# A change to a kernel

A Trainium2 kernel in Tile. Each change is traced through the code before it is run; then its result is given, and at the end why.

## The inputs

From the reference program:

~~~python
D_MODEL = 2048
BATCH = 1
SEQ = 256
DEPTH = 1
N_MEM = 256
ATT_HEAD_DIM = 128
ATT_WIDTH = D_MODEL // 2
ATT_HEADS = ATT_WIDTH // ATT_HEAD_DIM
MOBA_BLOCK = 256
MOBA_TOPK = 3
Q_CHUNK = 64
SGU_WIDTH = D_MODEL // 2
SGU_CHUNK = 128
SGU_GROUP_DIM = 128
SGU_GROUPS = SGU_WIDTH // SGU_GROUP_DIM
MEM_HEADS = 4
MEM_WIDTH = D_MODEL // 2
MEM_HEAD_DIM = MEM_WIDTH // MEM_HEADS
N_BRANCH = 3
DN_ALPHA = (2 * DEPTH) ** 0.25
DN_BETA = (8 * DEPTH) ** -0.25
LN_EPS = 1e-5
IN_WIDTHS = (ATT_WIDTH, ATT_WIDTH, ATT_WIDTH, ATT_WIDTH,
             SGU_WIDTH, SGU_WIDTH, SGU_WIDTH,
             MEM_WIDTH, MEM_WIDTH,
             N_BRANCH * D_MODEL)
kernel_name = 'moba_gmlp_memxattn_gated_hybrid'
_first_inputs = setup_inputs
_narrow_inputs = setup_inputs
~~~

The reference program's inputs, by name, type and shape:

~~~text
x: float32 [1, 256, 2048]
mem: float32 [1, 256, 2048]
w_in: float32 [2048, 15360]
w_mem_k: float32 [2048, 1024]
w_mem_v: float32 [2048, 1024]
w_s: float32 [8, 128, 128]
b_s: float32 [8, 128]
ln_v_g: float32 [1024]
ln_v_b: float32 [1024]
w_branch_attn: float32 [1024, 2048]
w_branch_sgu: float32 [1024, 2048]
w_branch_mem: float32 [1024, 2048]
w_out: float32 [2048, 2048]
ln_g: float32 [2048]
ln_b: float32 [2048]
~~~

## The kernel

This version passes the check below.

~~~python
from contextlib import ExitStack
import concourse.bass as bass
import concourse.tile as tile
from concourse import mybir
from concourse.masks import make_identity
from concourse._compat import with_exitstack
F32 = mybir.dt.float32
F32R = mybir.dt.float32r
AF = mybir.ActivationFunctionType
ALU = mybir.AluOpType
AX = mybir.AxisListType
P = 128
D = 2048
S = 256
W = 1024
KT = D // P
NH = 8
MH = 4
ALPHA = 2.0 ** 0.25
EPS = 1e-5
MASKED = -3.0e38
@with_exitstack
def decoder_layer(ctx, tc, xT, memT, x_tok, w_vg, w_va, w_mv, w_ug, w_zg, w_za, w_qk, w_mk, w_zc,
                  w_qc, w_gate, w_br, w_o, w_sT, b_s, lnv_g, lnv_b, ln_g, ln_b, out):
    nc = tc.nc
    const = ctx.enter_context(tc.tile_pool(name="const", bufs=1))
    big = ctx.enter_context(tc.tile_pool(name="big", bufs=1))
    wts = ctx.enter_context(tc.tile_pool(name="wts", bufs=1))
    act = ctx.enter_context(tc.tile_pool(name="act", bufs=1))
    work = ctx.enter_context(tc.tile_pool(name="work", bufs=2))
    acc = ctx.enter_context(tc.tile_pool(name="acc", bufs=5, space=bass.MemoryType.PSUM))
    aux = ctx.enter_context(tc.tile_pool(name="aux", bufs=3, space=bass.MemoryType.PSUM))
    def split(hi, lo, v):
        nc.scalar.activation(hi, v, AF.Copy)
        nc.vector.tensor_tensor(lo, v, hi.bitcast(F32), op=ALU.subtract)
    AHEAD_LOAD, AHEAD_SPLIT = 3, 1
    chunks = []
    raw, parts = {}, {}
    ptr = {"load": 0, "split": 0}
    def load_chunk(i):
        t = wts.tile([P, 2, 1024], F32, tag="raw", name=f"raw{i}", bufs=3)
        raw[i] = t
        nc.sync.dma_start(t, chunks[i])
    def split_chunk(i):
        parts[i] = []
        for h in range(2):
            hi = wts.tile([P, 1024], F32R, tag="hi", name=f"hi{i}_{h}", bufs=4)
            lo = wts.tile([P, 1024], F32R, tag="lo", name=f"lo{i}_{h}", bufs=4)
            split(hi, lo, raw[i][:, h])
            parts[i].append((hi, lo))
        del raw[i]
    def feed(i):
        while ptr["load"] < min(len(chunks), i + AHEAD_LOAD + 1):
            load_chunk(ptr["load"])
            ptr["load"] += 1
        while ptr["split"] < min(len(chunks), i + AHEAD_SPLIT + 1):
            split_chunk(ptr["split"])
            ptr["split"] += 1
        return parts.pop(i)
    used = [0]
    def next_chunk():
        i = used[0]
        used[0] += 1
        return feed(i)
    for kp in range(8):
        chunks.append(w_vg[kp])
    for w in (w_ug, w_zg):
        for j in range(8):
            chunks.append(w[j])
    def gates_before(m):
        return range(3) if m == 0 else range(2 * m + 1, min(2 * m + 3, 16))
    def gate_chunks(b):
        for m in range(8):
            for n in gates_before(m):
                chunks.append(w_gate[b * 16 + n])
            chunks.append(w_br[b * 8 + m])
    gate_chunks(1)
    for kp in range(8):
        chunks.append(w_va[kp])
    for j in range(8):
        chunks.append(w_za[j])
    for j in range(16):
        chunks.append(w_qk[j])
    gate_chunks(0)
    for kp in range(8):
        chunks.append(w_mv[kp])
    for w in (w_mk, w_zc, w_qc):
        for j in range(8):
            chunks.append(w[j])
    gate_chunks(2)
    for j in range(16):
        chunks.append(w_o[j])
    chunks = [c.rearrange("p (h f) -> p h f", h=2) for c in chunks]
    pending = []
    def tick():
        for item in list(pending):
            item.pop(0)()
            if not item:
                pending.remove(item)
    def flush():
        while pending:
            tick()
    def new_acc(name):
        return acc.tile([P, 512], F32, tag="acc", name=name)
    def tokens_out(xhl, load_x, name):
        ps = [[new_acc(f"{name}{t}{n}") for n in range(2)] for t in range(2)]
        for kp in range(8):
            if load_x is not None:
                load_x(kp)
            halves = next_chunk()
            for kk in range(2):
                k = 2 * kp + kk
                hi, lo = halves[kk]
                for t in range(2):
                    xh = xhl[:, k, t * P:(t + 1) * P]
                    xl = xhl[:, k, S + t * P:S + (t + 1) * P]
                    for n in range(2):
                        nc.tensor.matmul(ps[t][n], xh, hi[:, n * 512:(n + 1) * 512], start=(k == 0), stop=False)
                    for n in range(2):
                        nc.tensor.matmul(ps[t][n], xh, lo[:, n * 512:(n + 1) * 512], start=False, stop=False)
                    for n in range(2):
                        nc.tensor.matmul(ps[t][n], xl, hi[:, n * 512:(n + 1) * 512], start=False,
                                         stop=(k == KT - 1))
        return ps
    def channels_mm(ps, xhl, k, hi, lo, first, last):
        nc.tensor.matmul(ps, hi, xhl[:, k, :], start=first, stop=False)
        nc.tensor.matmul(ps[:, S:2 * S], lo, xhl[:, k, 0:S], start=False, stop=last)
    def channels_out(xhl, name):
        halves = next_chunk()
        ps = new_acc(name)
        for k in range(KT):
            hi, lo = halves[k // 8]
            c = (k % 8) * P
            channels_mm(ps, xhl, k, hi[:, c:c + P], lo[:, c:c + P], k == 0, k == KT - 1)
        return ps
    def joined(out_ap, ps):
        lo = work.tile([P, S], F32, tag="evlo", name="evlo", bufs=2)
        nc.scalar.activation(lo, ps[:, S:2 * S], AF.Copy)
        nc.vector.tensor_tensor(out_ap, ps[:, 0:S], lo, op=ALU.add)
    def load_split_act(srcT, hl):
        def go(kp):
            t = wts.tile([P, 2, S], F32, tag="xraw", name=f"xraw{kp}", bufs=3)
            nc.scalar.dma_start(t, srcT[:, 2 * kp:2 * kp + 2, :])
            split(hl[:, 2 * kp:2 * kp + 2, 0:S], hl[:, 2 * kp:2 * kp + 2, S:2 * S], t)
        return go
    def rstd_of(mv, n, name):
        v = work.tile([P, n], F32, tag="rs_v", name=f"{name}v")
        r = work.tile([P, n], F32, tag="rs_r", name=f"{name}r")
        t = work.tile([P, n], F32, tag="rs_t", name=f"{name}t")
        nc.vector.tensor_scalar(v, mv[:, :, 1], EPS, None, op0=ALU.add)
        nc.scalar.activation(r, v, AF.Sqrt)
        nc.vector.reciprocal(r, r)
        nc.vector.tensor_tensor(t, r, r, op=ALU.mult)
        nc.vector.tensor_tensor(t, t, v, op=ALU.mult)
        nc.vector.tensor_scalar(t, t, -0.5, 1.5, op0=ALU.mult, op1=ALU.add)
        nc.vector.tensor_tensor(r, r, t, op=ALU.mult)
        return r
    xhl = big.tile([P, KT, 2 * S], F32R, tag="hl", name="xhl", bufs=2)
    vps = tokens_out(xhl, load_split_act(xT, xhl), "vg")
    ident = const.tile([P, P], F32, name="ident")
    make_identity(nc, ident)
    mask = const.tile([P, 384], F32, name="mask")
    nc.gpsimd.memset(mask, 0.0)
    for c0 in (0, 256):
        nc.gpsimd.affine_select(out=mask[:, c0:c0 + P], in_=mask[:, c0:c0 + P], compare_op=ALU.is_ge,
                                fill=MASKED, base=0, pattern=[[-1, P]], channel_multiplier=1)
    lnv = big.tile([P, 2, W], F32, tag="macc", name="lnv")
    nc.gpsimd.dma_start(lnv[:, 0], lnv_g.partition_broadcast(P))
    nc.gpsimd.dma_start(lnv[:, 1], lnv_b.partition_broadcast(P))
    bsw = act.tile([P, 2, W], F32, tag="act8", name="bsw", bufs=3)
    nc.gpsimd.dma_start(bsw[:, 0], b_s.partition_broadcast(P))
    nc.gpsimd.dma_start(bsw[:, 1], w_sT)
    ws_m = bsw[:, 1].rearrange("p (g t) -> p g t", g=NH)
    nc.gpsimd.affine_select(out=ws_m, in_=ws_m, compare_op=ALU.is_ge,
                            fill=0.0, base=0, pattern=[[0, NH], [1, P]], channel_multiplier=-1)
    vg = act.tile([P, 2, W], F32, tag="act8", name="vg", bufs=3)
    vst = work.tile([P, 2, 2, 6], F32, tag="vst", name="vst")
    vmv = work.tile([P, 2, 2], F32, tag="vmv", name="vmv")
    for t in range(2):
        for n in range(2):
            nc.scalar.activation(vg[:, t, n * 512:(n + 1) * 512], vps[t][n], AF.Gelu_apprx_tanh)
            nc.vector.bn_stats(vst[:, t, n], vg[:, t, n * 512:(n + 1) * 512])
        nc.vector.bn_aggr(vmv[:, t], vst[:, t].rearrange("p a b -> p (a b)"))
    vr = rstd_of(vmv, 2, "vg")
    for t in range(2):
        nc.vector.tensor_scalar(vg[:, t], vg[:, t], vmv[:, t, 0:1], vr[:, t:t + 1], op0=ALU.subtract, op1=ALU.mult)
        nc.vector.tensor_tensor(vg[:, t], vg[:, t], lnv[:, 0], op=ALU.mult)
        nc.vector.tensor_tensor(vg[:, t], vg[:, t], lnv[:, 1], op=ALU.add)
    gu = act.tile([P, NH, S], F32, tag="act8", name="gu", bufs=3)
    for j in range(8):
        ps = channels_out(xhl, f"u{j}")
        joined(gu[:, j], ps)
        nc.scalar.activation(gu[:, j], gu[:, j], AF.Gelu_apprx_tanh)
        tick()
    yhl = {}
    def new_y(b):
        yhl[b] = big.tile([P, NH, 2 * S], F32R, tag="y", name=f"yhl{b}")
    def put_y(b, j, y):
        split(yhl[b][:, j, 0:S], yhl[b][:, j, S:2 * S], y)
    new_y(1)
    def sgu_mix(j, z):
        def go():
            ps = aux.tile([P, 2, P], F32, tag="aux", name=f"mix{j}")
            for c in range(2):
                nc.tensor.matmul(ps[:, c], vg[:, c, j * P:(j + 1) * P], ws_m[:, j], start=(c == 0), stop=(c == 1),
                                 skip_group_check=True)
            m = work.tile([P, 2, P], F32, tag="t256", name=f"m{j}", bufs=4)
            nc.vector.tensor_tensor(m, ps, bsw[:, 0, j * P:(j + 1) * P][:, None, :].to_broadcast([P, 2, P]),
                                    op=ALU.add)
            m2 = m.rearrange("p c t -> p (c t)")
            nc.vector.tensor_tensor(m2, m2, gu[:, j], op=ALU.mult)
            nc.vector.tensor_tensor(m2, m2, z, op=ALU.mult)
            put_y(1, j, m2)
        return go
    def silu_tile(xs, j, name, dst=None):
        ps = channels_out(xs, f"{name}{j}")
        z = work.tile([P, S], F32, tag="gate", name=f"{name}z{j}", bufs=4) if dst is None else dst
        joined(z, ps)
        nc.scalar.activation(z, z, AF.Silu)
        return z
    for j in range(8):
        z = silu_tile(xhl, j, "zg")
        tick()
        pending.append([sgu_mix(j, z)])
    macc = big.tile([P, KT, S], F32, tag="macc", name="macc")
    order = {1: 0, 0: 1, 2: 2}
    mhl = [None]
    def gated_branch(b):
        sg = {}
        for m in range(8):
            for n in gates_before(m):
                ps = channels_out(xhl, f"g{b}_{n}")
                g = work.tile([P, S], F32, tag="gate", name=f"sg{b}_{n}", bufs=4)
                joined(g, ps)
                nc.scalar.activation(g, g, AF.Sigmoid)
                sg[n] = g
                tick()
            halves = next_chunk()
            for i in range(2):
                n = 2 * m + i
                hi, lo = halves[i]
                ps = new_acc(f"b{b}_{n}")
                for k in range(8):
                    channels_mm(ps, yhl[b], k, hi[:, k * P:(k + 1) * P], lo[:, k * P:(k + 1) * P], k == 0, k == 7)
                br = work.tile([P, S], F32, tag="t256", name=f"br{b}_{n}", bufs=4)
                joined(br, ps)
                if order[b] == 0:
                    nc.vector.tensor_tensor(macc[:, n], br, sg[n], op=ALU.mult)
                else:
                    nc.vector.tensor_tensor(br, br, sg[n], op=ALU.mult)
                    nc.vector.tensor_tensor(macc[:, n], macc[:, n], br, op=ALU.add)
                if order[b] == 2:
                    split(mhl[0][:, n, 0:S], mhl[0][:, n, S:2 * S], macc[:, n])
    gated_branch(1)
    flush()
    vps = tokens_out(xhl, None, "va")
    va = act.tile([P, 2, W], F32, tag="act8", name="va", bufs=3)
    for t in range(2):
        for n in range(2):
            eng = nc.scalar if n else nc.vector
            dst = va[:, t, n * 512:(n + 1) * 512]
            if n:
                nc.scalar.activation(dst, vps[t][n], AF.Copy)
            else:
                nc.vector.tensor_copy(dst, vps[t][n])
    sza = act.tile([P, NH, S], F32, tag="act8", name="sza", bufs=3)
    for j in range(8):
        silu_tile(xhl, j, "za", sza[:, j])
        tick()
    new_y(0)
    SC = float(P) ** -0.5
    def moba_head(h, q, k):
        st = {}
        def scores():
            ps = aux.tile([P, 384], F32, tag="aux", name=f"s{h}")
            nc.tensor.matmul(ps[:, 0:P], q[:, 0:P], k[:, 0:P], start=True, stop=False, skip_group_check=True)
            nc.tensor.matmul(ps[:, P:384], q[:, P:S], k, start=False, stop=True, skip_group_check=True)
            p = work.tile([P, 384], F32, tag="prob", name=f"p{h}")
            nc.vector.scalar_tensor_tensor(p, ps, SC, mask, op0=ALU.mult, op1=ALU.add)
            mx = work.tile([P, 2], F32, tag="mx", name=f"mx{h}")
            sm = work.tile([P, 2], F32, tag="sm", name=f"sm{h}")
            for i, sl in enumerate((slice(0, P), slice(P, 384))):
                nc.vector.tensor_reduce(mx[:, i:i + 1], p[:, sl], axis=AX.X, op=ALU.max, negate=True)
            for i, sl in enumerate((slice(0, P), slice(P, 384))):
                nc.scalar.activation(p[:, sl], p[:, sl], AF.Exp, bias=mx[:, i:i + 1], scale=1.0,
                                     accum_out=sm[:, i:i + 1])
            nc.vector.reciprocal(sm, sm)
            for i, sl in enumerate((slice(0, P), slice(P, 384))):
                nc.vector.tensor_scalar(p[:, sl], p[:, sl], sm[:, i:i + 1], None, op0=ALU.mult)
            st["p"] = p
        def transposes():
            ps = aux.tile([P, 384], F32, tag="aux", name=f"pt{h}")
            for i in range(3):
                nc.tensor.transpose(ps[:, i * P:(i + 1) * P], st["p"][:, i * P:(i + 1) * P], ident)
            pt = work.tile([P, 384], F32, tag="probT", name=f"ptT{h}")
            nc.scalar.activation(pt, ps, AF.Copy)
            st["pt"] = pt
        def values():
            pt = st["pt"]
            ps = aux.tile([P, S], F32, tag="aux", name=f"o{h}")
            c = slice(h * P, (h + 1) * P)
            nc.tensor.matmul(ps, va[:, 0, c], pt[:, 0:S], start=True, stop=False)
            nc.tensor.matmul(ps[:, P:S], va[:, 1, c], pt[:, S:384], start=False, stop=True)
            y = work.tile([P, S], F32, tag="t256", name=f"ya{h}", bufs=4)
            nc.vector.tensor_tensor(y, ps, sza[:, h], op=ALU.mult)
            put_y(0, h, y)
        return [scores, transposes, values]
    for h in range(8):
        ps = channels_out(xhl, f"q{h}")
        q = work.tile([P, S], F32, tag="qk", name=f"qT{h}", bufs=4)
        joined(q, ps)
        tick()
        ps = channels_out(xhl, f"k{h}")
        k = work.tile([P, S], F32, tag="qk", name=f"kT{h}", bufs=4)
        joined(k, ps)
        tick()
        pending.append(moba_head(h, q, k))
    gated_branch(0)
    flush()
    memhl = big.tile([P, KT, 2 * S], F32R, tag="hl", name="memhl", bufs=2)
    vps = tokens_out(memhl, load_split_act(memT, memhl), "mv")
    mv = act.tile([P, 2, W], F32, tag="act8", name="mv", bufs=3)
    for t in range(2):
        nc.vector.tensor_copy(mv[:, t, 0:512], vps[t][0])
        nc.scalar.activation(mv[:, t, 512:1024], vps[t][1], AF.Copy)
    mk = act.tile([P, NH, S], F32, tag="act8", name="mk", bufs=3)
    for j in range(8):
        ps = channels_out(memhl, f"mk{j}")
        joined(mk[:, j], ps)
        tick()
    szc = act.tile([P, NH, S], F32, tag="act8", name="szc", bufs=3)
    for j in range(8):
        silu_tile(xhl, j, "zc", szc[:, j])
        tick()
    new_y(2)
    MSC = float(2 * P) ** -0.5
    def mem_head(h, q):
        st = {}
        def scores():
            ps = aux.tile([P, 2, S], F32, tag="aux", name=f"ms{h}")
            for t in range(2):
                for kk in range(2):
                    nc.tensor.matmul(ps[:, t], q[kk][:, t * P:(t + 1) * P], mk[:, 2 * h + kk],
                                     start=(t == 0 and kk == 0), stop=(t == 1 and kk == 1), skip_group_check=True)
            mx = work.tile([P, 2], F32, tag="mx", name=f"mmx{h}")
            sm = work.tile([P, 2], F32, tag="sm", name=f"msm{h}")
            nc.vector.tensor_reduce(mx, ps, axis=AX.X, op=ALU.max)
            nc.vector.tensor_scalar(mx, mx, -MSC, None, op0=ALU.mult)
            p = work.tile([P, 2, S], F32, tag="prob", name=f"mp{h}")
            for t in range(2):
                nc.scalar.activation(p[:, t], ps[:, t], AF.Exp, bias=mx[:, t:t + 1], scale=MSC,
                                     accum_out=sm[:, t:t + 1])
            nc.vector.reciprocal(sm, sm)
            for t in range(2):
                nc.vector.tensor_scalar(p[:, t], p[:, t], sm[:, t:t + 1], None, op0=ALU.mult)
            st["p"] = p
        def transposes():
            ps = aux.tile([P, 2, S], F32, tag="aux", name=f"mpt{h}")
            for mi in range(2):
                for t in range(2):
                    nc.tensor.transpose(ps[:, mi, t * P:(t + 1) * P], st["p"][:, t, mi * P:(mi + 1) * P], ident)
            pt = work.tile([P, 2, S], F32, tag="probT", name=f"mptT{h}")
            nc.scalar.activation(pt, ps, AF.Copy)
            st["pt"] = pt
        def values():
            pt = st["pt"]
            ps = aux.tile([P, 2, S], F32, tag="aux", name=f"mo{h}")
            for dt in range(2):
                c = slice((2 * h + dt) * P, (2 * h + dt + 1) * P)
                for mi in range(2):
                    nc.tensor.matmul(ps[:, dt], mv[:, mi, c], pt[:, mi], start=(dt == 0 and mi == 0),
                                     stop=(dt == 1 and mi == 1), skip_group_check=True)
            for dt in range(2):
                y = work.tile([P, S], F32, tag="t256", name=f"yc{h}_{dt}", bufs=4)
                nc.vector.tensor_tensor(y, ps[:, dt], szc[:, 2 * h + dt], op=ALU.mult)
                put_y(2, 2 * h + dt, y)
        return [scores, transposes, values]
    for h in range(MH):
        q = []
        for kk in range(2):
            ps = channels_out(xhl, f"qc{h}_{kk}")
            q.append(work.tile([P, S], F32, tag="qk", name=f"qc{h}_{kk}", bufs=4))
            joined(q[kk], ps)
            tick()
        pending.append(mem_head(h, q))
    mhl[0] = big.tile([P, KT, 2 * S], F32R, tag="hl", name="mhl", bufs=2)
    gated_branch(2)
    flush()
    xres = big.tile([P, 2, D], F32, tag="y", name="xres")
    nc.scalar.dma_start(xres, x_tok.rearrange("t p d -> p t d"))
    g_bc = act.tile([P, D], F32, tag="act8", name="g_bc", bufs=3)
    nc.scalar.dma_start(g_bc, ln_g.partition_broadcast(P))
    b_bc = act.tile([P, D], F32, tag="act8", name="b_bc", bufs=3)
    nc.scalar.dma_start(b_bc, ln_b.partition_broadcast(P))
    fst = work.tile([P, 2, 4, 6], F32, tag="fst", name="fst")
    for n in range(4):
        ps = [new_acc(f"o{n}_{t}") for t in range(2)]
        for kq in range(4):
            halves = next_chunk()
            for kk in range(4):
                k = 4 * kq + kk
                hi, lo = halves[kk // 2]
                c = slice((kk % 2) * 512, (kk % 2 + 1) * 512)
                for t in range(2):
                    mh = mhl[0][:, k, t * P:(t + 1) * P]
                    ml = mhl[0][:, k, S + t * P:S + (t + 1) * P]
                    nc.tensor.matmul(ps[t], mh, hi[:, c], start=(k == 0), stop=False)
                    nc.tensor.matmul(ps[t], mh, lo[:, c], start=False, stop=False)
                    nc.tensor.matmul(ps[t], ml, hi[:, c], start=False, stop=(k == KT - 1))
        for t in range(2):
            r = xres[:, t, n * 512:(n + 1) * 512]
            nc.vector.scalar_tensor_tensor(r, r, ALPHA, ps[t], op0=ALU.mult, op1=ALU.add)
            nc.vector.bn_stats(fst[:, t, n], r)
    for t in range(2):
        mv2 = work.tile([P, 1, 2], F32, tag="fmv", name=f"fmv{t}")
        nc.vector.bn_aggr(mv2[:, 0], fst[:, t].rearrange("p a b -> p (a b)"))
        rs = rstd_of(mv2, 1, f"f{t}")
        for n in range(4):
            c = slice(n * 512, (n + 1) * 512)
            r = xres[:, t, c]
            nc.vector.tensor_scalar(r, r, mv2[:, 0, 0:1], rs[:, 0:1], op0=ALU.subtract, op1=ALU.mult)
            nc.vector.tensor_tensor(r, r, g_bc[:, c], op=ALU.mult)
            nc.vector.tensor_tensor(r, r, b_bc[:, c], op=ALU.add)
            nc.sync.dma_start(out[t, :, c], r)
_ARGS = ['xT', 'memT', 'x_tok', 'w_vg', 'w_va', 'w_mv', 'w_ug', 'w_zg', 'w_za', 'w_qk', 'w_mk', 'w_zc',
         'w_qc', 'w_gate', 'w_br', 'w_o', 'w_sT', 'b_s', 'lnv_g', 'lnv_b', 'ln_g', 'ln_b']
def _layout(inputs):
    import numpy as np
    a = {n: np.asarray(v) for n, v in inputs.items()}
    def act_t(v):
        return v[0].T.reshape(KT, P, S).transpose(1, 0, 2)
    def stat(w):
        k, n = w.shape
        return w.reshape(k // P, P, n // P, P).transpose(2, 1, 0, 3).reshape(n // P, P, k)
    def mov(w):
        return w.reshape(8, 2, P, W).transpose(0, 2, 1, 3).reshape(8, P, 2 * W)
    w_in = a["w_in"]
    col = lambda i, n=W: w_in[:, i * W:i * W + n]
    q, k = stat(col(0)), stat(col(1))
    br = [a[n].reshape(8, P, 8, 2, P).transpose(2, 1, 3, 0, 4).reshape(8, P, 2 * W)
          for n in ("w_branch_attn", "w_branch_sgu", "w_branch_mem")]
    return {
        "xT": act_t(a["x"]),
        "memT": act_t(a["mem"]),
        "x_tok": a["x"].reshape(2, P, D),
        "w_vg": mov(col(5)),
        "w_va": mov(col(2)),
        "w_mv": mov(a["w_mem_v"]),
        "w_ug": stat(col(4)),
        "w_zg": stat(col(6)),
        "w_za": stat(col(3)),
        "w_qk": np.stack([q, k], 1).reshape(16, P, D),
        "w_mk": stat(a["w_mem_k"]),
        "w_zc": stat(col(8)),
        "w_qc": stat(col(7)),
        "w_gate": stat(w_in[:, 9 * W:]),
        "w_br": np.concatenate(br, 0),
        "w_o": a["w_out"].reshape(4, 4, P, 4, 512).transpose(3, 0, 2, 1, 4).reshape(16, P, D),
        "w_sT": a["w_s"].transpose(2, 0, 1).reshape(P, W),
        "b_s": a["b_s"].reshape(W),
        "lnv_g": a["ln_v_g"],
        "lnv_b": a["ln_v_b"],
        "ln_g": a["ln_g"],
        "ln_b": a["ln_b"],
    }
def kernel(**inputs):
    import numpy as _np
    import concourse.bacc as _bacc
    import concourse.tile as _tile
    from concourse import mybir as _mybir
    from concourse.bass_utils import run_bass_kernel_spmd as _run
    nc = _bacc.Bacc("TRN2", target_bir_lowering=False, num_devices=1)
    laid = _layout(inputs)
    arrays, args = {}, []
    for name in _ARGS:
        v = _np.ascontiguousarray(laid[name])
        arrays[f"in_{name}_dram"] = v
        args.append(nc.dram_tensor(f"in_{name}_dram", v.shape, _mybir.dt.from_np(v.dtype), kind="ExternalInput").ap())
    args.append(nc.dram_tensor("out_0_dram", (2, P, D), F32, kind="ExternalOutput").ap())
    with _tile.TileContext(nc) as tc:
        decoder_layer(tc, *args)
    r = _run(nc, [arrays], core_ids=[0])
    return _np.asarray(r.results[0]["out_0_dram"]).reshape(1, S, D)
~~~

## The check

Each version is built for the chip and then run in the instruction-level simulator with its race detector on. The run must end, and the outputs must be finite and agree with the reference within bounds. A version can fail by a data race, a semaphore race, a deadlock, NaN or inf, wrong values, a read of memory that it has not written, or a refusal by the build. The simulator fills memory that was never written with NaN and refuses most reads of bytes that still belong to an earlier tile. Tile gives a tile its slot at its first write; tiles of one tag take their slots in the order in which the code first writes them, while other ready work may be reordered; a deadlock over slots is found when the kernel is built. The race detector takes semaphore waits and drains, with what follows from them, as order. Queue order serves between TensorE's matmuls and transposes, except in the row-tile case below; on another engine it does not order a compute instruction's write after an earlier compute instruction's read, whatever the distance. It also counts as data races, when nothing orders them, two engines on one PSUM bank and 32-partition quadrant, reads included; two matmuls from different row tiles of one tiling mode into one bank and quadrant; and two Pool instructions in which different Q7 cores both read or both write the same 16 partitions, the cores being counted from each operand's start partition. A wait on an engine's compute instruction covers its earlier compute instructions. Most reads of SBUF or PSUM bytes last written under another tensor's name are refused, padding included.

## Change 1, to the kernel above

~~~diff
--- before.py
+++ after.py
@@ -40,13 +40,18 @@
     def load_chunk(i):
         t = wts.tile([P, 2, 1024], F32, tag="raw", name=f"raw{i}", bufs=3)
         raw[i] = t
-        nc.sync.dma_start(t, chunks[i])
+        if i > 0:
+            nc.sync.dma_start(t, chunks[i])
     def split_chunk(i):
         parts[i] = []
         for h in range(2):
             hi = wts.tile([P, 1024], F32R, tag="hi", name=f"hi{i}_{h}", bufs=4)
             lo = wts.tile([P, 1024], F32R, tag="lo", name=f"lo{i}_{h}", bufs=4)
-            split(hi, lo, raw[i][:, h])
+            for c in range(0, 1024, 512 if i == 0 else 1024):
+                e = slice(c, c + (512 if i == 0 else 1024))
+                if i == 0:
+                    nc.sync.dma_start(raw[i][:, h, e], chunks[i][:, h, e])
+                split(hi[:, e], lo[:, e], raw[i][:, h, e])
             parts[i].append((hi, lo))
         del raw[i]
     def feed(i):
@@ -140,8 +145,13 @@
     def load_split_act(srcT, hl):
         def go(kp):
             t = wts.tile([P, 2, S], F32, tag="xraw", name=f"xraw{kp}", bufs=3)
-            nc.scalar.dma_start(t, srcT[:, 2 * kp:2 * kp + 2, :])
-            split(hl[:, 2 * kp:2 * kp + 2, 0:S], hl[:, 2 * kp:2 * kp + 2, S:2 * S], t)
+            if kp == 0:
+                for kk in range(2):
+                    nc.sync.dma_start(t[:, kk], srcT[:, kk, :])
+                    split(hl[:, kk, 0:S], hl[:, kk, S:2 * S], t[:, kk])
+            else:
+                nc.sync.dma_start(t, srcT[:, 2 * kp:2 * kp + 2, :])
+                split(hl[:, 2 * kp:2 * kp + 2, 0:S], hl[:, 2 * kp:2 * kp + 2, S:2 * S], t)
         return go
     def rstd_of(mv, n, name):
         v = work.tile([P, n], F32, tag="rs_v", name=f"{name}v")
@@ -477,7 +487,7 @@
         arrays[f"in_{name}_dram"] = v
         args.append(nc.dram_tensor(f"in_{name}_dram", v.shape, _mybir.dt.from_np(v.dtype), kind="ExternalInput").ap())
     args.append(nc.dram_tensor("out_0_dram", (2, P, D), F32, kind="ExternalOutput").ap())
-    with _tile.TileContext(nc) as tc:
+    with _tile.TileContext(nc, schedule_with_timeline_sim=True) as tc:
         decoder_layer(tc, *args)
     r = _run(nc, [arrays], core_ids=[0])
     return _np.asarray(r.results[0]["out_0_dram"]).reshape(1, S, D)
~~~

### Trace

1. The diff by hunk.
- Hunk 1, `load_chunk`: no DMA for `i == 0`; tile `raw0` (tag "raw", bufs=3, [128, 2, 1024] F32) is still declared there.
- Hunk 1, `split_chunk`: chunk 0 is loaded in four sync DMAs of [128, 512] into `raw0[:, h, e]`, each followed by a `split` into `hi0_h[:, e]`, `lo0_h[:, e]` (tags "hi", "lo", bufs=4). Other chunks keep one split of 1024 columns per half.
- Hunk 2, `go`: the "xraw" loads (bufs=3, [128, 2, 256]) move from the scalar queue to the sync queue; `kp == 0` becomes two DMAs and two splits into `hl[:, kk]`. This touches `xhl` and `memhl` (tag "hl").
- Hunk 3: `TileContext` gets `schedule_with_timeline_sim=True`.

2. Slices in `split_chunk`. For `i == 0`, `range(0, 1024, 512)` gives c = 0, 512 and e = 0:512, 512:1024. With h = 0, 1 the four DMAs cover all 2 × 1024 columns of `raw0`. `chunks[0]` is `w_vg[0]` rearranged to [128, 2, 1024], so `chunks[0][:, h, e]` is [128, 512] with 2048-byte contiguous rows, matching the destination. For `i = 1` and the last chunk, the range gives c = 0 only and e = 0:1024, the whole half. Each `split` reads exactly the slice that the DMA on the line above wrote under the name `raw0`. The matmuls read `hi[:, n * 512:(n + 1) * 512]`, n = 0, 1, both written.

3. Slices in `go`. For `kp == 0`, `t[:, kk]` and `srcT[:, kk, :]` are both [128, 256] F32, and `hl[:, kk, 0:S]`, `hl[:, kk, S:2 * S]` are [128, 256] F32R. With kp = 0, `kk` equals `2 * kp + kk`, so k = 0, 1 get the same data as before. kp = 1..7 use `2 * kp:2 * kp + 2`, up to 14:16. The DMAs are plain F32 to F32 copies, so no cast asks for the GpSimd queue. `hi.bitcast(F32)` acts on a slice with a unit last step and 4-byte elements on both sides; element offsets of 512 are aligned.

4. Program order of the first writes of tag "raw". The first `next_chunk()` calls `feed(0)`. The load loop runs while `ptr["load"] < 0 + 3 + 1 = 4`:
- `load_chunk(0)`: declares `raw0`, writes nothing.
- `load_chunk(1)`, `(2)`, `(3)`: `nc.sync.dma_start(t, chunks[i])` writes `raw1`, `raw2`, `raw3`.
The split loop then runs while `ptr["split"] < 2`:
- `split_chunk(0)`: first write of `raw0`, by `nc.sync.dma_start(raw[i][:, h, e], chunks[i][:, h, e])`.
- `split_chunk(1)`: reads `raw1`.
Before the change the first-write order was raw0, raw1, raw2, raw3, and `raw3` waited for the release of `raw0`. After it the order is raw1, raw2, raw3, raw0.

5. Slots of tag "raw". Tile gives a slot at the first write, and tiles of one tag are first written in code order. With bufs=3, `raw1`, `raw2`, `raw3` take the three slots. `raw0` is fourth and needs one of them released. Can any be released without `raw0`?
- `raw1` is released after `split_chunk(1)` has read both halves: `split(hi1_0, lo1_0, ...)` and `split(hi1_1, lo1_1, ...)`.
- `raw2` after `split_chunk(2)`, traced in `feed(1)`.
- `raw3` after `split_chunk(3)`, traced in `feed(2)`.
None of those splits has a data dependency on chunk 0. If ready work can be reordered, split 1 could run first, free a slot, and let `raw0` load. That suspicion of an escape is tested next.

6. Slots of tags "hi" and "lo". The code first writes `hi0_0`, `hi0_1`, `hi1_0`, `hi1_1`, then `hi2_0` and onward; "lo" follows the same order. Four slots are enough for chunks 0 and 1 by count, but the order rule also binds these tags: `hi1_0` is not first written before `hi0_0`. The first write of `hi0_0` is `nc.scalar.activation(hi, v, AF.Copy)` with `v = raw0[:, 0, 0:512]`, which needs the first `raw0` DMA. So:
- `raw0` DMA waits for a free "raw" slot;
- a slot frees only on release of `raw1`, `raw2` or `raw3`;
- each release needs a first write of `hi1_*`, `hi2_*` or `hi3_*`;
- those come after the first write of `hi0_0`;
- `hi0_0` waits for the `raw0` DMA.
The escape of step 5 is closed and the cycle is complete. For `raw2` and `raw3` it is tighter still: `hi2_0` is the fifth "hi" tile and needs `hi0_0` released by the k = 0 matmuls.

7. Can the `raw0` DMA be moved ahead of the `raw3` DMA? Both are first writes of tag "raw", so their order is the code's: `raw3` first. No other line reads `raw1`..`raw3`, and `del raw[i]` only drops a Python reference. No line breaks the cycle.

8. Tag "xraw" on the sync queue. In `tokens_out`, `load_x(kp)` precedes `next_chunk()`. Code order of the sync DMAs at the start: xraw0 (two DMAs), raw1, raw2, raw3, raw0 pieces, xraw1, raw4, xraw2, raw5. `xraw3` needs `xraw0` released, which takes only its two splits into `xhl`. `xraw1` and later stand behind the blocked `raw0` in code order, but they add no cycle of their own. For `memhl`, `xraw0` needs a slot from the first pass, long released, and `memhl` is the second "hl" tile of bufs=2. Each `xraw` read follows its own DMA as a tracked dependency.

9. Steady state of "raw". `feed(1)` loads `raw4` and splits chunk 2; `feed(50)` loads `raw53` and splits chunk 51; the last calls are capped by `len(chunks)`. For i > 0 the code emits the same instructions, so the fault is confined to the first `feed`. No pool grows: tags, shapes and bufs are the same. PSUM tiles and `start` flags are not touched.

10. The new keyword. The Trainium skill does not say what `schedule_with_timeline_sim` does, and `TileContext` is not printed. A rejected keyword would stop the build earlier, but nothing printed shows that. A different timing model changes priorities among ready work; the cycle of step 6 rests on slot counts and first-write order, not on timing.

11. Weighing. Steps 2, 3, 8 and 9 close: slices cover their tiles, operands are legal, every read has a writer under the same name. Steps 4 to 7 give a slot cycle at the very first `feed(0)`: three "raw" slots held by `raw1`..`raw3`, `raw0` fourth, and the "hi"/"lo" first writes ordered behind chunk 0. It holds on every schedule that keeps the per-tag order, so it ranks above the merely possible refusal of the keyword. The remaining doubt is whether the new scheduling mode relaxes that order. The forecast is a deadlock over slots, found when the kernel is built.

Verdict before the run: it deadlocks (chance of passing: 10 in 100).

### Result

The version deadlocked.

~~~text
DeadlockException: Deadlock detected!
Tile raw0_88 (needed by I-97, InstDMACopy from kernel.py::53) is waiting for a slot of tag 'raw' of pool 'wts' (bufs=3); all of that tag's slots are held by raw1_89, raw2_91, raw3_93.
If the tiles on a line above must be live at the same time, raise bufs= for their tag or give some of them another tag.
  line 490, in kernel: with _tile.TileContext(nc, schedule_with_timeline_sim=True) as tc:
~~~

## Trying a fix

Steps 4 to 6 found this: raw0_88, needed by DMA I-97, waits on the three slots of tag 'raw' held by raw1_89, raw2_91 and raw3_93. One repair is to first write `raw0` inside `load_chunk(0)`, keeping its four piece loads and leaving only the splits in `split_chunk`.

~~~diff
--- before.py
+++ after.py
@@ -43,4 +43,8 @@
         if i > 0:
             nc.sync.dma_start(t, chunks[i])
+        else:
+            for h in range(2):
+                for c in range(0, 1024, 512):
+                    nc.sync.dma_start(t[:, h, c:c + 512], chunks[i][:, h, c:c + 512])
     def split_chunk(i):
         parts[i] = []
@@ -50,6 +54,4 @@
             for c in range(0, 1024, 512 if i == 0 else 1024):
                 e = slice(c, c + (512 if i == 0 else 1024))
-                if i == 0:
-                    nc.sync.dma_start(raw[i][:, h, e], chunks[i][:, h, e])
                 split(hi[:, e], lo[:, e], raw[i][:, h, e])
             parts[i].append((hi, lo))
~~~

The first-write order becomes raw0, raw1, raw2, raw3, so only `raw3` waits, and it waits for the splits of `raw0`, whose "hi" and "lo" slots are free. The four pieces still cover both halves, each split reads one loaded piece, and no space total changes. The left risk is a fault in the later "xraw" loads or under the new scheduling keyword, hidden by the early deadlock; the message shows the keyword was accepted. Chance of passing: 88 in 100.

The patched version passed the check.

The pass confirms the cause and bears out the forecast: no fault behind the deadlock showed, though the patched version was not run on a chip. The patch cures the fault for the check. It gives up only the placing of chunk 0's piece loads between the splits, after the loads of chunks 1 to 3; the four pieces, the split per piece, the "xraw" loads on the sync queue and the scheduling keyword stay.

## Why change 1 failed

Tile gives a slot at the first write, not at the `tile()` call, and a tag's tiles are first written in code order; the check's description states both. The message does not say why no holder is released, but the same rule gives the closing edge: the splits of chunks 1 to 3 first write "hi" and "lo" tiles that come after `hi0_0` and `lo0_0`, and the first writes of those two wait for `raw0`. The original kernel also has four "raw" tiles in `feed(0)`, but `raw0` came first and `raw3` waited only for the splits of chunk 0.

On a chip. The build stops while the instructions are being ordered, so no program exists and nothing reaches a chip.

The trace in hindsight. Steps 4 and 5 decided it and hold: they set the first-write order against `bufs=3`, and the message names the same holders and the same waiter. Step 6 supplied the closing edge through "hi" and "lo", which the message neither names nor contradicts. The first result settles the doubts of steps 10 and 11: `schedule_with_timeline_sim=True` is accepted, since the build reached slot scheduling, and it did not let `raw0` take a slot ahead of `raw3`. The trace named no second fault, and the patched version showed none.

To carry over. When a change moves a tile's first write past the first writes of other tiles of its tag, as in a prefetch loop, list the first writes of that tag in code order against `bufs`. Then check that the tiles holding the slots can be released without the tile that waits for a slot, the first-write order of the other tags included.
